# A change to a kernel

A Trainium2 kernel in raw Bass. Each change is traced through the code before it is run; then its result is given, and at the end why.

## The inputs

From the reference program:

~~~python
D_MODEL = 1024
BATCH = 1
SEQ = 1024
DEPTH = 1
HEAD_DIM = 64
D_A = D_MODEL // 4
D_B = 3 * D_MODEL // 8
D_C = 3 * D_MODEL // 8
D_MIX = D_A + D_B + D_C
N_HEADS_A = D_A // HEAD_DIM
N_BLOCKS_B = D_B // HEAD_DIM
N_HEADS_C = D_C // HEAD_DIM
CHUNK = 128
CONV_B = 4
LRU_C = 8.0
LORA_W = 64
LORA_A = 64
LORA_G = 128
D_FF = 2816
CONV_FF = 3
N_MOD = 6
EPS = 1e-6
LN_EPS = 1e-5
GN_EPS = 64e-5
P_A = 2 * D_A
P_B = 2 * D_B
P_C = 3 * D_C + LORA_W + LORA_A + LORA_G
P_IN = P_A + P_B + P_C
_first_inputs = first_inputs
_narrow_inputs = first_inputs
CHUNK_2 = 64
D_MIX_2 = D_MODEL
S5_WIDTH = D_MIX_2 // 2
S5_GROUP = 16
S5_GROUPS = S5_WIDTH // S5_GROUP
S5_STATE = 64
S5_DT_MIN = 0.001
S5_DT_MAX = 0.1
RET_WIDTH = D_MIX_2 - S5_WIDTH
RET_HEADS = 4
RET_DV = RET_WIDTH // RET_HEADS
RET_DK = RET_DV // 2
D_IN = S5_WIDTH + 2 * RET_HEADS * RET_DK + 2 * RET_WIDTH
CONV_W = 3
ROPE_BASE = 10000.0
DEEPNORM_ALPHA = (2.0 * DEPTH) ** 0.25
DEEPNORM_BETA = (8.0 * DEPTH) ** -0.25
def setup_inputs(seed=0):
    out = dict(first_inputs(seed))
    for name, value in second_inputs(seed + 1).items():
        if name != "x":
            out[name + "_2"] = value
    return out
def setup_inputs(seed=0):
    import zlib
    import numpy as np
    out = dict(_drawn_inputs(seed))
    spreads = {}
    factors = {'rwkv_k_k': 2.694, 's5_lambda_re_2': 3.237, 's5_glu_b_2': 8.0, 's5_out_gain_2': 4.303}
    for name, (base, spread) in spreads.items():
        noise = np.random.default_rng([zlib.crc32(name.encode()), seed]).standard_normal(out[name].shape)
        drawn = base * np.exp(spread * noise) if base else spread * noise
        out[name] = __import__('jax').numpy.asarray(drawn.astype(out[name].dtype))
    for name, factor in factors.items():
        out[name] = (out[name] * factor).astype(out[name].dtype)
    return out
~~~

## The kernel

This version passes the check below. Parts that the changes do not touch are left out, as marked.

~~~python
from contextlib import ExitStack
import numpy as np
import concourse.bass as bass
from concourse import mybir
F32 = mybir.dt.float32
BF16 = mybir.dt.bfloat16
F32R = mybir.dt.float32r
I32 = mybir.dt.int32
ALU = mybir.AluOpType
ACT = mybir.ActivationFunctionType
P = 128
D = 1024
S = 1024
# ... lines 14 to 17 left out
EPS = 1e-6
LN_EPS = 1e-5
# ... lines 20 to 40 left out
NVEC = _at
# ... lines 42 to 49 left out
NCONST = _at
# ... lines 51 to 54 left out
        at, n = CONST[name]
# ... lines 56 to 84 left out
    half = 32
# ... lines 86 to 91 left out
def build(nc, a):
    with ExitStack() as ctx:
        sems, counts = {}, {}
        def E(name):
            if name not in sems:
                sems[name] = ctx.enter_context(nc.semaphore(name))
            return sems[name]
        def sb(name, shape, dt=F32):
            return ctx.enter_context(nc.sbuf_tensor(name, shape, dt))
        with nc.sbuf_tensor("work", [P, 47, S], F32) as W:
# ... lines 102 to 109 left out
        par = sb("par", [P, NVEC])
        cst = sb("cst", [P, NCONST])
        sm = sb("small", [P, 320])
# ... lines 113 to 119 left out
        def w(slot):
            if slot >= 48:
                return EX[:, slot - 48, :]
            return W[:, slot, :] if slot < 47 else slot_47[:, :]
        def col(name, i=0, n=1):
            return par[:, COL[name] + i:COL[name] + i + n]
        def const(name):
            at, n = CONST[name]
            return cst[:, at:at + n]
        def small(at, n=1):
            return sm[:, at:at + n]
        def bank(b):
            return PT[b // 2][:, (b % 2) * 512:(b % 2) * 512 + 512]
        MOD, G1, G2, OMM, CLRU, NCLRU, OMKA, EPSC, PMID, PEND, STAT = 0, 48, 56, 64, 76, 80, 84, 88, 92, 116, 140
        RS, KKS, GNS = 220, 232, 248
        X, H = 0, 8
        U, V, T, XR, G, LRU2 = 16, 0, 2, 5, 18, 32
        RR, KK, VV, XWA, XG = 21, 24, 27, 30, 31
        Z, B, GG, BV = 0, 3, (6, 7, 32), (33, 34, 37)
        T1, T2, T3, T4 = 47, 48, 49, 50
        CB, MODRING = 33, 21
        WRAW, HLO = 35, 38
        CA, CB_, CC, CD = (8, 9, 10), (11, 12, 13), (14, 15, 38), (39, 40, 41)
# ... lines 143 to 146 left out
        plan, place, ordinal = [], {}, {}
        n_by = {"act": 0, "dve": 0}
        def use(name, eng):
            n_by[eng] += 1
            place[name] = len(plan)
            ordinal[name] = n_by[eng]
# ... lines 153 to 164 stand in the diff
            use(f"c{j}", "dve")
        BESIDE = (("c1", "c4", "c7"), ("c2", "c5", "c8"), ("o0", "o1", "o2"))
        for i in range(3):
            first, second, third = BESIDE[i]
# ... lines 169 to 184 left out
        for nm in ("ss2", "rb2", "ssf", "rbf"):
# ... lines 186 to 199 left out
        NJOBS2 = len(JOBS2)
        job2 = {nm: n for n, (nm, _) in enumerate(JOBS2)}
        for item in ORDER2:
# ... lines 203 to 209 left out
            else:
                for nm, eng in S5_STEPS[item[0]]:
                    use(f"{nm}{item[1]}", eng)
        for nm, eng in [("sc0", "dve"), ("kt0", "act"), ("sc1", "dve"), ("kt1", "act"), ("sc2", "dve"), ("sc3", "dve"),
# ... lines 214 to 228 stand in the diff
            counts[name] = counts.get(name, 0) + 1
            ins.then_inc(E(name), 1)
            eng.wait_ge(E(name), counts[name])
            return counts[name]
        def filled(eng, name):
            eng.wait_ge(E("pt_filled"), place[name] + 1)
        def emptied(eng, ins, name, who):
            did(eng, ins, f"pt_emptied_{who}")
        def claim(pe, name):
            at = place[name] - 4
# ... lines 239 to 245 stand in the diff
        def p1_raw(n):
            return M27[:, WRAW - 27 + n % 2, :]
        def p1_hi(n):
            return WR[:, n % 3, :]
        def p1_lo(n):
            return M45[:, :, :].rearrange("p a n -> p (a n)").bitcast(BF16)[:, (n % 3) * S:(n % 3) * S + S]
        def hi(slot):
            return HR[:, slot - H, :]
        def top_half(ap):
            return ap.bitcast(BF16)[:, 1::2]
        def lo(slot, i):
            return w(slot + i // 2).bitcast(BF16)[:, (i % 2) * S:(i % 2) * S + S]
        def token_sums(pe, name, src, rhs, n):
            claim(pe, name)
# ... lines 260 to 265 stand in the diff
            pe.wait_ge(E(ready[0]), ready[1])
            for st in range(8):
                ins = pe.matmul(pt(name)[:, st * P:(st + 1) * P], rows(st), const("ident"), start=True, stop=True,
                                skip_group_check=True)
            ins.then_inc(E("pt_filled"), 1)
        def one_row(st):
            return small(RS + st).to_broadcast([P, P])
        def head_rows(pe, name, ready, at):
            claim(pe, name)
            pe.wait_ge(E(ready[0]), ready[1])
            for st in range(8):
                for h in range(2):
                    ins = pe.matmul(pt(name)[h * HD:(h + 1) * HD, st * P:(st + 1) * P],
                                    small(at + 2 * st + h).to_broadcast([P, HD]), const("ident"), start=True, stop=True,
                                    skip_group_check=True)
# ... lines 281 to 284 left out
        def stats_matmuls(pe, name, src, n, weights, ready, per=1):
# ... lines 286 to 294 left out
        def linear(pe, name, weights, rhs_slots, wait=None, ready=None):
# ... lines 296 to 380 left out
            def V_(ins, name="dve_step"):
                return did(dve, ins, name)
# ... lines 383 to 588 left out
        def rstd_act(act, n):
            act.wait_ge(E("rstd_recip"), n)
            did(act, act.activation(small(RS, 8), small(RS, 8), ACT.Sqrt), "rstd_sqrt")
        def rstd_dve(dve, name, scale, eps):
            filled(dve, name)
            did(dve, dve.tensor_scalar(small(RS, 8), pt(name)[:, 0:8], scale, eps, ALU.mult, ALU.add), "pt_emptied_dve")
            did(dve, dve.reciprocal(small(RS, 8), small(RS, 8)), "rstd_recip")
# ... lines 596 to 611 left out
        def after_core_dve(dve):
            def V_(ins, name="dve_step"):
                return did(dve, ins, name)
# ... lines 615 to 617 left out
                V_(dve.tensor_tensor(w(Z + i), w(Z + i), pt(f"gm{i}")[:, :], ALU.subtract), "pt_emptied_dve")
# ... lines 619 to 642 left out
            for k in range(9):
# ... lines 644 to 646 left out
                if k > 0:
                    dve.wait_ge(E("rhs_hi"), 8 + k)
                    V_(dve.scalar_tensor_tensor(lo(HLO, k - 1), w(SQ2[k - 1]), small(MOD + 24 + k - 1),
                                                hi(H + k - 1).bitcast(F32),
                                                ALU.add, ALU.subtract), "rhs_split")
# ... lines 652 to 669 stand in the diff
            return HR[:, k, :] if t == 0 else HR0[:, k, :]
# ... lines 671 to 674 left out
        FH = FT // 2
        WCOLS = FH * P
# ... lines 677 to 679 left out
        def w_hi(n, cols):
            return WR[:, :, :].rearrange("p a n -> p (a n)")[:, (n % 2) * WCOLS:(n % 2) * WCOLS + cols]
        def w_lo(n, cols):
            flat = M45[:, :, :].rearrange("p a n -> p (a n)").bitcast(BF16)
            return flat[:, (n % 2) * WCOLS:(n % 2) * WCOLS + cols]
        def hidden_lo(j):
            return M27[:, j // 2, :].bitcast(BF16)[:, (j % 2) * S:(j % 2) * S + S]
        JOBS = 2 * (2 * FH + 8)
# ... lines 688 to 717 left out
        def ffn_pt(t, n):
            return PT[(FFN_PT[t] + n) % 4]
        def pt_released(at):
            t, half, i = at // JOBS, at % JOBS // (JOBS // 2), at % (JOBS // 2)
            if i < 2 * FH:
                return E("ffn_product" if i % 2 else "ffn_conv"), FT * t + FH * half + i // 2 + 1
            return E("ffn_added"), 16 * t + 8 * half + i - 2 * FH + 1
        def ffn_pe(pe, t):
# ... lines 726 to 749 stand in the diff
                        else:
# ... lines 751 to 760 stand in the diff
                    at = JOBS * t + n
                    pe.wait_ge(E("ffn_w_split"), at + 1)
                    pe.wait_ge(*pt_released(at - 4))
                    for ks in (range(FH - 1), (FH - 1,)):
                        for h in range(2):
                            seq = slice(h * 512, h * 512 + 512)
                            early = m == 0 and h == 0
                            ins = passes(ffn_pt(t, n)[:, seq], n, WCOLS, ks, lambda k: HH[:, k, seq],
                                         lambda k: hidden_lo(k)[:, seq], ks[0] == 0, ks[0] > 0,
                                         (lambda k: pe.wait_ge(E("ffn_hidden"), FT * t + FH * half + k + 1))
# ... lines 771 to 823 left out
        COS_, SIN_, BR, BRS, CLS, TMP = 32, 33, 34, 37, 6, 47
# ... lines 825 to 828 left out
        CL = flat28[:, 0:1152].rearrange("p (g j c) -> p g j c", g=8, j=9)
# ... lines 830 to 843 left out
        KZ, SCS, STB, QX = (28, 29, 30, 31), (32, 33, 37, 34), (5, 6), (22, 23)
        TS, YS, YSLO, YRLO = (38, 39, 40, 41), (16, 17, 18, 19), 38, 28
        RVS = GNS
# ... lines 847 to 869 left out
        def mixer2_sp(sp):
            def load(n):
                if n < NJOBS2:
                    if n < 2:
                        sp.wait_ge(E("ffn_w_split"), JOBS)
                    else:
                        sp.wait_ge(E("w_split"), NJOBS1 + n - 1)
                    sp.dma_start(p2_raw(n), p2_src(n)).then_inc(E(f"w_in{n % 2}"), 16)
# ... lines 878 to 881 left out
            sp.wait_ge(E("ffn_w_used"), JOBS)
            sp.dma_start(w(SCOEF)[:, 512:640], a["s5_cols"]).then_inc(E("s5_in"), 16)
            sp.dma_start(NROW, a["n_row"]).then_inc(E("s5_in"), 16)
            for k in range(8):
                if k < 7:
                    sp.wait_ge(E("x2"), k + 1)
# ... lines 888 to 900 stand in the diff
                        sp.wait_ge(E("pt_emptied_act"), ordinal[f"b2u{q}"])
# ... lines 902 to 911 left out
            sp.dma_start(W[:, GLUW:GLUW + 2, :], a["w_glu"]).then_inc(E("glu_in"), 16)
            filled(sp, "b2g3")
# ... lines 914 to 920 stand in the diff
            ffn_sp(sp, 1, a["w_up_2"], a["w_down_2"])
            for k in range(8):
                sp.wait_ge(E("x4_ready"), k + 1)
                sp.dma_start(a["out"][:, k, :], w(H + k)).then_inc(E("out"), 16)
            sp.wait_ge(E("out"), 128)
        def mixer2_pool(pool):
            def G_(ins, name="pool_step"):
                return did(pool, ins, name)
            def split_lo(n):
                if n < NJOBS2:
                    pool.wait_ge(E("w_hi"), NJOBS1 + n + 1)
                    G_(pool.tensor_tensor(p1_lo(n), p2_raw(n), p1_hi(n).bitcast(F32), ALU.subtract), "w_split")
# ... lines 933 to 953 left out
            def outputs(q):
                if q > 0:
                    pool.wait_ge(E("pt_filled"), place[f"yy{q - 1}"] + 1)
                dst = CL[:, :, 1:9, :]
# ... lines 958 to 961 left out
                dst = view(CLS)
                G_(pool.tensor_tensor(dst, bc(C2, q), pw(PWR, q, False, 1), ALU.mult))
                G_(pool.tensor_tensor(view(TMP), bc(C1, q), pw(PWI, q, False, 1), ALU.mult))
# ... lines 965 to 981 stand in the diff
                elif it[0] == "B" and it[1] < 3:
# ... lines 983 to 989 stand in the diff
                return pe.matmul(o, l, r, start=start, stop=stop, skip_group_check=True)
            def three(o, whi, wlo, xhi, xlo, first, last):
# ... lines 992 to 996 left out
            def proj2(it):
# ... lines 998 to 1000 left out
                for h in range(2):
                    seq = slice(h * 512, h * 512 + 512)
# ... lines 1003 to 1009 left out
                ins.then_inc(E("pt_filled"), 1)
            def first_pair():
                for n in range(2):
# ... lines 1013 to 1019 stand in the diff
                            ins = three(pt(f"b2u{n}")[:, seq], *weights(n, k), hi(H + k)[:, seq], lo(HLO, k)[:, seq],
                                        k == 0, k == 7)
                        if k == 7:
                            ins.then_inc(E("pt_filled"), 1)
            def values(r):
                for v in (2 * r, 2 * r + 1):
                    claim(pe, f"b2v{v}")
                for kp in range(4):
                    n = job2[f"V{r}k{kp}"]
                    pe.wait_ge(E("w_split"), NJOBS1 + n + 1)
                    for s in range(4):
                        tok = slice((4 * r + s) * P, (4 * r + s + 1) * P)
# ... lines 1032 to 1163 left out
            pe.wait_ge(E("pt_emptied_act"), ordinal["roB1"])
            for h in range(4):
                stats_matmuls(pe, f"rm{h}", SCS[h], 1, const("ones"), None)
            ones = const("ones")[:, 0:1]
# ... lines 1168 to 1178 stand in the diff
                token_rows(pe, f"rr{h}", ("ret_sqrt", h + 1), lambda st, h=h: small(RVS + 8 * h + st).to_broadcast([P, P]))
            def out_part(part, y_hi, y_lo, split):
                for m in range(8):
                    n = job2[f"p{part}{m // 2}"]
                    claim(pe, f"p{m}{part}")
                    if m % 2 == 0:
                        pe.wait_ge(E("w_split"), NJOBS1 + n + 1)
                    for h in range(2):
                        seq = slice(h * 512, h * 512 + 512)
# ... lines 1188 to 1197 left out
                    ins.then_inc(E("pt_filled"), 1)
            out_part("a", lambda k: HR0[:, k, :], lambda k: lo(YSLO, k), "y_s5_split")
            out_part("b", lambda k: HR0[:, 4 + k, :], lambda k: lo(YRLO, k), "y_ret_split")
            for t, sq, base in ((1, range(26, 34), 24), (2, range(0, 8), 32)):
# ... lines 1202 to 1214 stand in the diff
        def mixer2_act(act):
            def A_(dst, src, func, name, **kw):
                return did(act, act.activation(dst, src, func, **kw), name)
            TWO_PI = 6.283185
            ys = a["y_scratch"].rearrange("(g c) (s n) -> s c g n", c=16, s=8)
            def split_hi(n):
                if n < NJOBS2:
                    act.wait_ge(E(f"w_in{n % 2}"), 16 * ((NJOBS1 + 9 - n % 2) // 2 + n // 2 + 1))
                    A_(p1_hi(n), p2_raw(n), ACT.Copy, "w_hi")
            act.wait_ge(E("ffn_w_used"), JOBS)
# ... lines 1225 to 1309 left out
            for h in range(4):
                act.wait_ge(E("pt_emptied_dve"), ordinal[f"rm{h}"])
                A_(w(KZ[h]), w(SCS[h]), ACT.Square, "ret_squares")
# ... lines 1313 to 1324 stand in the diff
                    act.wait_ge(E("y_s5"), m + 1)
                else:
                    act.wait_ge(E("pt_emptied_dve"), ordinal["rs5"])
# ... lines 1328 to 1334 left out
            for t, sq in ((1, range(26, 34)), (2, range(0, 8))):
                for k in range(8):
                    if k < 7:
                        act.wait_ge(E("centered"), 7 * (t - 1) + k + 1)
# ... lines 1339 to 1344 stand in the diff
                        act.wait_ge(E("ln_scaled"), 7 * (t - 1) + k + 1)
                    else:
                        act.wait_ge(E("pt_emptied_dve"), ordinal[f"rl{t}"])
# ... lines 1348 to 1352 left out
        def mixer2_dve(dve):
            def V_(ins, name="dve_step"):
                return did(dve, ins, name)
# ... lines 1356 to 1409 left out
            def tables(q):
# ... lines 1411 to 1419 left out
                V_(dve.tensor_scalar(t, w(SIN_), 0.25, None, ALU.add))
# ... lines 1421 to 1426 stand in the diff
                    continue
# ... lines 1428 to 1436 left out
                    V_(dve.tensor_tensor(s, s, p, ALU.add), "pt_emptied_dve")
# ... lines 1438 to 1443 left out
                    V_(dve.tensor_tensor(w(TP), w(TP), pt(f"tp{q}")[:, :], ALU.add), "pt_emptied_dve")
# ... lines 1445 to 1449 left out
                    V_(dve.tensor_tensor(w(GS), pt(f"xx{q}")[:, :], w(COS_), ALU.mult), "pt_emptied_dve")
                    filled(dve, f"xs{q}")
                    V_(dve.tensor_tensor(w(BRS), pt(f"xs{q}")[:, :], w(SIN_), ALU.mult), "pt_emptied_dve")
# ... lines 1453 to 1501 left out
            dve.wait_ge(E("pt_emptied_act"), ordinal["glu3"])
# ... lines 1503 to 1507 left out
            def variance(h):
                filled(dve, f"rv{h}")
# ... lines 1510 to 1519 stand in the diff
                if m < 4:
                    V_(dve.scalar_tensor_tensor(w(YS[m]).rearrange("p (n s) -> p s n", s=8),
# ... lines 1522 to 1537 left out
            for m in range(8):
                filled(dve, f"p{m}a")
                dve.wait_ge(E(f"x_in{3 * (m // 4)}"), 32 if m >= 4 else 48)
                V_(dve.scalar_tensor_tensor(w(H + m), w(H + m), ALPHA, pt(f"p{m}a")[:, :], ALU.mult, ALU.add), "pt_emptied_dve")
            for m in range(8):
                filled(dve, f"p{m}b")
                V_(dve.tensor_tensor(w(H + m), w(H + m), pt(f"p{m}b")[:, :], ALU.add), "pt_emptied_dve")
                add_x(dve, 0, m)
            for t in (1, 2):
                filled(dve, f"lm{t}")
# ... lines 1548 to 1554 stand in the diff
                                                ALU.mult), "ln_scaled" if k < 7 else "pt_emptied_dve")
# ... lines 1556 to 1562 left out
                    ffn_dve(dve, 1, "ffn_conv_w_2", None, ALPHA)
# ... lines 1564 to 1580 stand in the diff
                    sp.wait_ge(E("mod_head"), 16)
# ... lines 1582 to 1584 left out
                sp.dma_start(W[:, at:at + 4, :], a["w_mod"][:, 16 + 4 * g:20 + 4 * g, :])                    .then_inc(E(f"mod_tail_in{g % 2}"), 16)
# ... lines 1586 to 1605 left out
        def _(pool):
            for n in range(NJOBS1):
                pool.wait_ge(E("w_hi"), n + 1)
                did(pool, pool.tensor_tensor(p1_lo(n), p1_raw(n), p1_hi(n).bitcast(F32), ALU.subtract), "w_split")
            core_pool(pool)
            pool.wait_ge(E("pt_emptied_dve"), ordinal["f4"])
            ffn_pool(pool, 0)
            mixer2_pool(pool)
            pool.wait_ge(E("pt_filled"), place["p7b"] + 1)
            ffn_pool(pool, 1)
# ... lines 1616 to 1628 stand in the diff
                if 0 in halves:
                    claim(pe, name)
                    pe.wait_ge(E("w_split"), n + 1)
# ... lines 1632 to 1639 stand in the diff
                        pe.matmul(out, top_half(p1_hi(n))[:, k * P:k * P + P], lo(HLO, k)[:, seq], start=False, stop=False,
                                  skip_group_check=True)
                    for k in range(8):
                        ins = pe.matmul(out, p1_lo(n)[:, k * P:k * P + P], top_half(hi(H + k)[:, seq]), start=False,
# ... lines 1644 to 1687 stand in the diff
            for j in (9, 10, 0, 3, 6):
# ... lines 1689 to 1702 left out
            for i in range(3):
                first, second, third = BESIDE[i]
# ... lines 1705 to 1717 left out
            after_core_pe(pe)
# ... lines 1719 to 1758 stand in the diff
            for i in range(3):
                filled(act, f"xr{i}")
# ... lines 1761 to 1833 left out
        def _(dve):
# ... lines 1835 to 1859 stand in the diff
            V_(dve.tensor_tensor(small(CLRU, 3), small(NCLRU, 3), col("lru_lambda", 0, 3), ALU.max), "lam_abs")
# ... lines 1861 to 1895 left out
                V_(dve.tensor_tensor(vv, vv, w(T + 1)[:, at:at + 256].unsqueeze(1).to_broadcast([P, 8, 256]), op), "v_normed")
# ... lines 1897 to 1925 left out
            V_(dve.tensor_tensor(small(MOD + 16, 32), small(MOD + 16, 32), col("b_mod", 16, 32), ALU.add), "dve_step")
# ... lines 1927 to 1960 left out
                V_(dve.tensor_scalar(small(KKS, 16), pt(f"kks{i}")[:, 0:16], 1e-24, None, ALU.max), "pt_emptied_dve")
                V_(dve.reciprocal(small(KKS, 16), small(KKS, 16)), "kk_recip")
                filled(dve, f"kkb{i}")
                V_(dve.tensor_tensor(kk, kk, pt(f"kkb{i}")[:, :], ALU.mult), "pt_emptied_dve")
# ... lines 1965 to 1978 left out
                V_(dve.tensor_tensor(w(BV[i]), pt(f"bon{i}")[:, :], v, ALU.mult), "pt_emptied_dve")
# ... lines 1980 to 1991 left out
    cols = np.concatenate([rows(g["s5_lambda_re_2"][0]), rows(g["s5_lambda_im_2"][0]), spread(g["s5_log_step_2"][0]),
                           np.tile(g["s5_d_2"][0].reshape(S5_G, 16).T, (8, 1))], 1)
    bc = np.concatenate([stack(bre, bim), stack(bim, bre), stack(cre, cim), stack(cim, cre)], 1).reshape(P, 2, 1024)
    w_in = g["w_in_2"][0]
# ... lines 1996 to 2027 left out
    w_in = g["w_in"][0]
# ... lines 2029 to 2031 left out
        "w_in": tiles(w_in), "w_v": w_in[:, 256:512].reshape(8, P, 256).transpose(1, 0, 2).reshape(P, 2, 1024),
# ... lines 2033 to 2052 left out
~~~

## The check

Each version is built for the chip and then run in the instruction-level simulator with its race detector on. The run must end, and the outputs must be finite and agree with the reference within bounds. A version can fail by a data race, a semaphore race, a deadlock, NaN or inf, wrong values, a read of memory that it has not written, or a refusal by the build. The simulator fills memory that was never written with NaN and refuses most reads of bytes that still belong to an earlier tile. The race detector takes semaphore waits and drains, with what follows from them, as order. Queue order serves between TensorE's matmuls and transposes, except in the row-tile case below; on another engine it does not order a compute instruction's write after an earlier compute instruction's read, whatever the distance. It also counts as data races, when nothing orders them, two engines on one PSUM bank and 32-partition quadrant, reads included; two matmuls from different row tiles of one tiling mode into one bank and quadrant; and two Pool instructions in which different Q7 cores both read or both write the same 16 partitions, the cores being counted from each operand's start partition. A wait on an engine's compute instruction covers its earlier compute instructions. Most reads of SBUF or PSUM bytes last written under another tensor's name are refused, padding included.

## Change 1, to the kernel above

~~~diff
--- before.py
+++ after.py
@@ -153,12 +153,14 @@
             plan.append((name, eng))
         def pt(name):
             return PT[place[name] % 4]
-        for nm, eng in [("ss1", "dve"), ("rb1", "dve"), ("uA0", "act"), ("vA0", "act"), ("vA1", "act"), ("uA1", "act"),
-                        ("xr0", "dve"), ("xr1", "dve"), ("xr2", "dve"),
-                        ("mx00", "dve"), ("mx01", "dve"), ("mx10", "dve"), ("mx11", "dve")]:
+        for nm, eng in [("ss1", "act"), ("cs1", "dve"), ("rb1", "dve"), ("uA0", "act"), ("uA1", "act"), ("vA0", "act"),
+                        ("vA1", "act"), ("xr0", "dve"), ("xr1", "dve"), ("xr2", "dve")]:
             use(nm, eng)
         for i in range(3):
             use(f"yg{i}", "act")
+            if i == 0:
+                for nm in ("mx00", "mx01", "mx10", "mx11"):
+                    use(nm, "dve")
             use(f"ra{i}", "act")
             use(f"ix{i}", "act")
         for j in (9, 10, 0, 3, 6):
@@ -214,15 +216,16 @@
                         ("glu0", "act"), ("glu1", "act"), ("glu2", "act"), ("glu3", "act"),
                         ("roA0", "act"), ("roA1", "act"), ("kv0", "dve"), ("kv1", "dve"), ("roB0", "act"), ("roB1", "act"),
                         ("rm0", "dve"), ("rm1", "dve"), ("rm2", "dve"), ("rm3", "dve"), ("rv0", "dve"), ("rv1", "dve"),
-                        ("ss5", "dve"), ("rv2", "dve"), ("rv3", "dve"), ("rs5", "dve"),
-                        ("rr0", "dve"), ("rr1", "dve"), ("rr2", "dve"), ("rr3", "dve")]:
+                        ("rv2", "dve"), ("ss5", "dve"), ("rv3", "dve"), ("rs5", "dve"), ("rr0", "dve"), ("rr1", "dve"),
+                        ("rr2", "dve"), ("rr3", "dve")]:
             use(nm, eng)
         for part in "ab":
             for m in range(8):
                 use(f"p{m}{part}", "dve")
         for t in (1, 2):
             use(f"lm{t}", "dve")
-            use(f"lv{t}", "dve")
+            use(f"lv{t}", "act")
+            use(f"lc{t}", "dve")
             use(f"rl{t}", "dve")
         FFN_PT = [place[nm] + 1 for nm in ("rb2", "rl1")]
         def did(eng, ins, name):
@@ -239,7 +242,7 @@
             if at >= 0:
                 other, who = plan[at]
                 pe.wait_ge(E(f"pt_emptied_{who}"), ordinal[other])
-        JOBS1 = [("uA0", 0), ("vA1", None), ("vA1", None), ("uA1", 1)] + [(f"xr{i}", 4 + i) for i in range(3)] + [
+        JOBS1 = [("uA0", 0), ("uA1", 1), ("vA1", None), ("vA1", None)] + [(f"xr{i}", 4 + i) for i in range(3)] + [
             (f"yg{i}", 7 + i) for i in range(3)] + [(f"c{j}", 10 + j) for j in (9, 10, 0, 3, 6, 1, 4, 7, 2, 5, 8)]
         NJOBS1 = len(JOBS1)
         job1 = {nm: n for n, (nm, _) in enumerate(JOBS1)}
@@ -260,6 +263,25 @@
             for st in range(8):
                 ins = pe.matmul(pt(name)[:, n * st:n * st + n], src[:, st * P:(st + 1) * P], rhs, start=True, stop=True,
                                 skip_group_check=True)
+            ins.then_inc(E("pt_filled"), 1)
+        ROW = 47
+        def row_sums(pe, name, src, counts):
+            claim(pe, name)
+            for k, s in enumerate(src):
+                pe.wait_ge(E("squares"), counts[k])
+                for h in range(2):
+                    ins = pe.matmul(pt(name)[0:1, h * 512:h * 512 + 512], const("ones")[:, 0:1],
+                                    w(s)[:, h * 512:h * 512 + 512], start=(k == 0), stop=(k == 7), skip_group_check=True)
+            ins.then_inc(E("pt_filled"), 1)
+        def row_kept(act, name):
+            filled(act, name)
+            emptied(act, act.activation(w(ROW)[0:1, :], pt(name)[0:1, :], ACT.Copy), name, "act")
+        def row_columns(pe, name, row):
+            claim(pe, name)
+            pe.wait_ge(E("pt_emptied_act"), ordinal[row])
+            for st in range(8):
+                ins = pe.matmul(pt(name)[:, st:st + 1], w(ROW)[0:1, st * P:(st + 1) * P], const("ones")[0:1, 0:1],
+                                start=True, stop=True, skip_group_check=True)
             ins.then_inc(E("pt_filled"), 1)
         def token_rows(pe, name, ready, rows):
             claim(pe, name)
@@ -652,18 +674,13 @@
             ffn_dve(dve, 0, "ffn_conv_w", lambda m: small(MOD + 40 + m), None)
             rstd_dve(dve, "ssf", 1.0 / D, EPS)
             filled(dve, "rbf")
-            for k in range(9):
-                if k < 8:
-                    V_(dve.scalar_tensor_tensor(w(X + k), w(X + k), col("norm_final", k), pt("rbf")[:, :], ALU.mult, ALU.mult),
-                       "x2" if k < 7 else "pt_emptied_dve")
-                if k > 0:
-                    dve.wait_ge(E("rhs_hi"), 16 + k)
-                    V_(dve.tensor_tensor(lo(HLO, k - 1), w(X + k - 1), hi(H + k - 1).bitcast(F32), ALU.subtract), "rhs_split")
+            for k in range(8):
+                V_(dve.scalar_tensor_tensor(w(X + k), w(X + k), col("norm_final", k), pt("rbf")[:, :], ALU.mult, ALU.mult),
+                   "x2" if k < 7 else "pt_emptied_dve")
         def add_square(dve, squares, base, k):
             if k >= 1:
                 dve.wait_ge(E("squares"), base + k + 1)
                 did(dve, dve.tensor_tensor(w(squares[0]), w(squares[0]), w(squares[k]), ALU.add), "square_sums")
-        X_ORDER = (0, 1, 4, 5, 2, 3, 6, 7)
         XSUM = (23, 38)
         XB = (X, H)
         def x_hi(t, k):
@@ -726,24 +743,42 @@
             def claim_first(n):
                 other, who = plan[FFN_PT[t] - 4 + n]
                 pe.wait_ge(E(f"pt_emptied_{who}"), ordinal[other])
-            def passes(out, n, cols, ks, x_hi, x_lo, first, last, wait=None):
+            def passes(out, n, cols, ks, rhs_hi, rhs_lo, first, last, wait=None):
                 for k in ks:
                     if wait:
                         wait(k)
-                    pe.matmul(out, w_hi(n, cols)[:, k * P:k * P + P], x_hi(k), start=first and k == ks[0], stop=False,
+                    pe.matmul(out, w_hi(n, cols)[:, k * P:k * P + P], rhs_hi(k), start=first and k == ks[0], stop=False,
                               skip_group_check=True)
                 for k in ks:
-                    pe.matmul(out, top_half(w_hi(n, cols))[:, k * P:k * P + P], x_lo(k), start=False, stop=False,
+                    pe.matmul(out, top_half(w_hi(n, cols))[:, k * P:k * P + P], rhs_lo(k), start=False, stop=False,
                               skip_group_check=True)
                 for k in ks:
-                    ins = pe.matmul(out, w_lo(n, cols)[:, k * P:k * P + P], top_half(x_hi(k)), start=False,
+                    ins = pe.matmul(out, w_lo(n, cols)[:, k * P:k * P + P], top_half(rhs_hi(k)), start=False,
                                     stop=last and k == ks[-1], skip_group_check=True)
                 return ins
+            def first_pair(t):
+                for n in range(2):
+                    pe.wait_ge(E("ffn_w_split"), JOBS * t + n + 1)
+                    claim_first(n)
+                for k in range(8):
+                    pe.wait_ge(E("rhs_split"), 8 + 8 * t + k + 1)
+                    for n in range(2):
+                        for h in range(2):
+                            seq = slice(h * 512, h * 512 + 512)
+                            ins = passes(ffn_pt(t, n)[:, seq], n, D, (k,), lambda k: x_hi(t, k)[:, seq],
+                                         lambda k: lo(HLO, k)[:, seq], k == 0, k == 7)
+                        if k == 7:
+                            ins.then_inc(E("ffn_w_used"), 1)
             n = 0
             for half in range(2):
                 for j in range(FH):
                     for g in range(2):
                         at = JOBS * t + n
+                        if half == 0 and j == 0:
+                            if g == 0:
+                                first_pair(t)
+                            n += 1
+                            continue
                         pe.wait_ge(E("ffn_w_split"), at + 1)
                         if n >= 4:
                             pe.wait_ge(*pt_released(at - 4))
@@ -751,10 +786,8 @@
                             claim_first(n)
                         for h in range(2):
                             seq = slice(h * 512, h * 512 + 512)
-                            early = half == 0 and j == 0 and g == 0 and h == 0
                             ins = passes(ffn_pt(t, n)[:, seq], n, D, range(8), lambda k: x_hi(t, k)[:, seq],
-                                         lambda k: lo(HLO, k)[:, seq], True, True,
-                                         (lambda k: pe.wait_ge(E("rhs_split"), 8 + 16 * t + k + 1)) if early else None)
+                                         lambda k: lo(HLO, k)[:, seq], True, True)
                         ins.then_inc(E("ffn_w_used"), 1)
                         n += 1
                 for m in range(8):
@@ -888,13 +921,14 @@
                 else:
                     sp.wait_ge(E("pt_emptied_dve"), ordinal["rbf"])
                 sp.dma_start(a["x2_scratch"][:, k, :], w(X + k)).then_inc(E("x2_out"), 16)
+            load(2)
             for it in ORDER2:
                 if isinstance(it, str):
                     for n in jobs_of(it):
-                        load(n + 2)
+                        load(n + 3)
                 if it == "u0":
                     sp.wait_ge(E("x2_out"), 128)
-                    sp.wait_ge(E("rhs_split"), 16 + 8)
+                    sp.wait_ge(E("x2_split"), 8)
                     sp.dma_start(w(RETC)[:, 0:768], a["ret"]).then_inc(E("ret_in"), 16)
                 if it == "q0":
                     for q in range(4):
@@ -914,7 +948,7 @@
             for h in range(2):
                 sp.dma_start(W[:, H + 4 * h:H + 4 * h + 4, :], a["x2_scratch"][:, 4 * h:4 * h + 4, :])\
                     .then_inc(E(f"x_in{3 * h}"), 16)
-            for n in range(job2["pa2"], NJOBS2):
+            for n in range(job2["pa3"], NJOBS2):
                 load(n)
             sp.wait_ge(E("y_ret_split"), 4)
             sp.wait_ge(E("w_split"), NJOBS1 + NJOBS2)
@@ -965,17 +999,21 @@
                 G_(pool.tensor_tensor(dst, dst, view(TMP), ALU.subtract), "cls_ready")
             split_lo(0)
             split_lo(1)
+            for k in range(8):
+                pool.wait_ge(E("rhs_hi"), 16 + k + 1)
+                G_(pool.tensor_tensor(lo(HLO, k), w(X + k), hi(H + k).bitcast(F32), ALU.subtract), "x2_split")
             pool.wait_ge(E("ffn_w_used"), JOBS)
             G_(pool.memset(BPAD, 0.0))
+            split_lo(2)
             pool.wait_ge(E("x2_out"), 128)
-            pool.wait_ge(E("rhs_split"), 16 + 8)
+            pool.wait_ge(E("x2_split"), 8)
             G_(pool.memset(w(P1), 0.0), "s5_zeroed")
             G_(pool.memset(w(P2), 0.0), "s5_zeroed")
             for it in ORDER2:
                 if isinstance(it, str):
                     for n in jobs_of(it):
-                        split_lo(n + 2)
-                    if it == "u3":
+                        split_lo(n + 3)
+                    if it == "u2":
                         pool.wait_ge(E("s5_coefs"), 1)
                         inputs(0)
                         outputs(0)
@@ -983,7 +1021,7 @@
                     inputs(it[1] + 1)
                 elif it[0] == "C" and it[1] < 3:
                     outputs(it[1] + 1)
-            for n in range(job2["pa2"], NJOBS2):
+            for n in range(job2["pa3"], NJOBS2):
                 split_lo(n)
         def mixer2_pe(pe):
             def mm(o, l, r, start=True, stop=True):
@@ -1013,7 +1051,7 @@
                     claim(pe, f"b2u{n}")
                     pe.wait_ge(E("w_split"), NJOBS1 + n + 1)
                 for k in range(8):
-                    pe.wait_ge(E("rhs_split"), 16 + k + 1)
+                    pe.wait_ge(E("x2_split"), k + 1)
                     for n in range(2):
                         for h in range(2):
                             seq = slice(h * 512, h * 512 + 512)
@@ -1168,11 +1206,10 @@
             def variance(h):
                 pe.wait_ge(E("ret_squares"), h + 1)
                 token_sums(pe, f"rv{h}", w(KZ[h]), ones, 1)
-            variance(0)
-            variance(1)
+            for h in range(3):
+                variance(h)
             pe.wait_ge(E("s5_sums"), 3)
             token_sums(pe, "ss5", w(YS[0]), ones, 1)
-            variance(2)
             variance(3)
             token_rows(pe, "rs5", ("rstd_sqrt", 4), one_row)
             for h in range(4):
@@ -1202,13 +1239,8 @@
                 if t == 2:
                     pe.wait_ge(E("ffn_added"), 32)
                 stats_matmuls(pe, f"lm{t}", [XSUM[t - 1]], 1, const("ones"), ("x_sums", 7 * t - 1))
-                claim(pe, f"lv{t}")
-                for k in range(8):
-                    pe.wait_ge(E("squares"), base + k + 1)
-                    for st in range(8):
-                        ins = pe.matmul(pt(f"lv{t}")[:, st:st + 1], w(sq[k])[:, st * P:(st + 1) * P], ones,
-                                        start=(k == 0 and st == 0), stop=(k == 7 and st == 7), skip_group_check=True)
-                ins.then_inc(E("pt_filled"), 1)
+                row_sums(pe, f"lv{t}", sq, range(base + 1, base + 9))
+                row_columns(pe, f"lc{t}", f"lv{t}")
                 token_rows(pe, f"rl{t}", ("rstd_sqrt", 4 + t), one_row)
                 if t == 1:
                     ffn_pe(pe, 1)
@@ -1313,12 +1345,10 @@
             for m in range(4):
                 act.wait_ge(E("s5_gated"), m + 1)
                 A_(w(YS[m]), w(TS[m]), ACT.Square, "s5_squares")
-            act.wait_ge(E("ret_recip"), 2)
-            for h in range(2):
-                A_(small(RVS + 8 * h, 8), small(RVS + 8 * h, 8), ACT.Sqrt, "ret_sqrt")
-            rstd_act(act, 4)
-            act.wait_ge(E("ret_recip"), 4)
-            for h in range(2, 4):
+            for h in range(4):
+                if h == 3:
+                    rstd_act(act, 4)
+                act.wait_ge(E("ret_recip"), h + 1)
                 A_(small(RVS + 8 * h, 8), small(RVS + 8 * h, 8), ACT.Sqrt, "ret_sqrt")
             for m in range(4):
                 if m < 3:
@@ -1339,6 +1369,7 @@
                     else:
                         act.wait_ge(E("pt_emptied_dve"), ordinal[f"lm{t}"])
                     A_(w(sq[k]), w(H + k), ACT.Square, "squares")
+                row_kept(act, f"lv{t}")
                 rstd_act(act, 4 + t)
                 for k in range(8):
                     if k < 7:
@@ -1421,6 +1452,7 @@
                 V_(dve.tensor_scalar(w(GS), t, RND, RND, ALU.add, ALU.subtract))
                 V_(dve.tensor_tensor(t, t, w(GS), ALU.subtract), "s5_table_args")
             dve.wait_ge(E("x2_out"), 128)
+            dve.wait_ge(E("x2_split"), 8)
             tables(0)
             for it in ORDER2:
                 if isinstance(it, str):
@@ -1510,10 +1542,9 @@
                 V_(dve.tensor_scalar(small(RVS + 8 * h, 8), pt(f"rv{h}")[:, 0:8], 1.0 / P, LN_EPS, ALU.mult, ALU.add),
                    "pt_emptied_dve")
                 V_(dve.reciprocal(small(RVS + 8 * h, 8), small(RVS + 8 * h, 8)), "ret_recip")
-            variance(0)
-            variance(1)
+            for h in range(3):
+                variance(h)
             rstd_dve(dve, "ss5", 1.0 / 512, LN_EPS)
-            variance(2)
             variance(3)
             filled(dve, "rs5")
             for m in range(5):
@@ -1548,7 +1579,7 @@
                 for k in range(8):
                     V_(dve.scalar_tensor_tensor(w(H + k), pt(f"lm{t}")[:, :], -1.0 / D, w(H + k), ALU.mult, ALU.add),
                        "centered" if k < 7 else "pt_emptied_dve")
-                rstd_dve(dve, f"lv{t}", 1.0 / D, LN_EPS)
+                rstd_dve(dve, f"lc{t}", 1.0 / D, LN_EPS)
                 filled(dve, f"rl{t}")
                 for k in range(8):
                     V_(dve.scalar_tensor_tensor(w(H + k), w(H + k), col(f"ln{t}_g_2", k), pt(f"rl{t}")[:, :], ALU.mult,
@@ -1564,17 +1595,14 @@
         block = ctx.enter_context(nc.Block())
         @block.sync
         def _(sp):
-            for q in range(2):
-                sp.dma_start(W[:, X + 2 * q:X + 2 * q + 2, :], a["xT"][:, 2 * q:2 * q + 2, :]).then_inc(E(f"x_in{q}"), 16)
             sp.dma_start(w(CB), a["c_rows"]).then_inc(E("c_in"), 16)
-            for q in (0, 2):
-                sp.dma_start(W[:, 16 + 4 * q:20 + 4 * q, :] if q < 1 else W[:, 24:28, :],
-                             a["w_mod"][:, 4 * q:4 * q + 4, :]).then_inc(E(f"mod_in{q}"), 16)
+            for q in (2, 3, 0):
+                sp.dma_start(W[:, 16 + 4 * q:20 + 4 * q, :], a["w_mod"][:, 4 * q:4 * q + 4, :]).then_inc(E(f"mod_in{q}"), 16)
             def load(n):
                 nm, at = JOBS1[n]
                 if n >= 2:
                     sp.wait_ge(E("w_split"), n - 1)
-                src = a["w_v"][:, n - 1, :] if at is None else a["w_in"][at]
+                src = a["w_v"][:, n - 2, :] if at is None else a["w_in"][at]
                 sp.dma_start(p1_raw(n), src).then_inc(E(f"w_in{n % 2}"), 16)
             def load_mod(g):
                 if g == 0:
@@ -1616,13 +1644,8 @@
         @block.tensor
         def _(pe):
             pe.wait_ge(E("par_in"), 16)
-            claim(pe, "ss1")
-            for n, k in enumerate(X_ORDER):
-                pe.wait_ge(E("squares"), n + 1)
-                for st in range(8):
-                    ins = pe.matmul(pt("ss1")[:, st:st + 1], w(H + k)[:, st * P:(st + 1) * P], const("ones")[:, 0:1],
-                                    start=(n == 0 and st == 0), stop=(n == 7 and st == 7), skip_group_check=True)
-            ins.then_inc(E("pt_filled"), 1)
+            row_sums(pe, "ss1", range(H, H + 8), range(1, 9))
+            row_columns(pe, "cs1", "ss1")
             token_rows(pe, "rb1", ("rstd_sqrt", 1), one_row)
             def proj(name, halves=(0, 1)):
                 n = job1[name]
@@ -1632,8 +1655,6 @@
                 for h in halves:
                     out, seq = pt(name)[:, h * 512:h * 512 + 512], slice(h * 512, h * 512 + 512)
                     for k in range(8):
-                        if n == 0 and h == 0:
-                            pe.wait_ge(E("rhs_split"), k + 1)
                         pe.matmul(out, p1_hi(n)[:, k * P:k * P + P], hi(H + k)[:, seq], start=(k == 0), stop=False,
                                   skip_group_check=True)
                     for k in range(8):
@@ -1644,44 +1665,62 @@
                                         stop=(k == 7), skip_group_check=True)
                 if 1 in halves:
                     ins.then_inc(E("pt_filled"), 1)
-            proj("uA0")
+            for n in range(2):
+                claim(pe, f"uA{n}")
+                pe.wait_ge(E("w_split"), n + 1)
+            for k in range(8):
+                pe.wait_ge(E("rhs_split"), k + 1)
+                for n in range(2):
+                    for h in range(2):
+                        out, seq = pt(f"uA{n}")[:, h * 512:h * 512 + 512], slice(h * 512, h * 512 + 512)
+                        pe.matmul(out, p1_hi(n)[:, k * P:k * P + P], hi(H + k)[:, seq], start=(k == 0), stop=False,
+                                  skip_group_check=True)
+                        pe.matmul(out, top_half(p1_hi(n))[:, k * P:k * P + P], lo(HLO, k)[:, seq], start=False, stop=False,
+                                  skip_group_check=True)
+                        ins = pe.matmul(out, p1_lo(n)[:, k * P:k * P + P], top_half(hi(H + k)[:, seq]), start=False,
+                                        stop=(k == 7), skip_group_check=True)
+                    if k == 7:
+                        ins.then_inc(E("pt_filled"), 1)
             for g in range(2):
                 claim(pe, f"vA{g}")
                 if g == 0:
-                    pe.wait_ge(E("w_split"), 3)
+                    pe.wait_ge(E("w_split"), 4)
                 for t in range(4):
                     tok = slice((4 * g + t) * P, (4 * g + t + 1) * P)
                     out = pt(f"vA{g}")[:, t * 256:t * 256 + 256]
                     for k in range(8):
                         cols = slice((k % 4) * 256, (k % 4) * 256 + 256)
-                        pe.matmul(out, hi(H + k)[:, tok], p1_hi(1 + k // 4)[:, cols], start=(k == 0), stop=False,
+                        pe.matmul(out, hi(H + k)[:, tok], p1_hi(2 + k // 4)[:, cols], start=(k == 0), stop=False,
                                   skip_group_check=True)
                     for k in range(8):
                         cols = slice((k % 4) * 256, (k % 4) * 256 + 256)
-                        pe.matmul(out, lo(HLO, k)[:, tok], top_half(p1_hi(1 + k // 4))[:, cols], start=False, stop=False,
+                        pe.matmul(out, lo(HLO, k)[:, tok], top_half(p1_hi(2 + k // 4))[:, cols], start=False, stop=False,
                                   skip_group_check=True)
                     for k in range(8):
                         cols = slice((k % 4) * 256, (k % 4) * 256 + 256)
-                        ins = pe.matmul(out, top_half(hi(H + k)[:, tok]), p1_lo(1 + k // 4)[:, cols], start=False,
+                        ins = pe.matmul(out, top_half(hi(H + k)[:, tok]), p1_lo(2 + k // 4)[:, cols], start=False,
                                         stop=(k == 7), skip_group_check=True)
                 ins.then_inc(E("pt_filled"), 1)
-            for name in ("uA1", "xr0", "xr1", "xr2"):
+            for name in ("xr0", "xr1", "xr2"):
                 proj(name)
-            for i in range(2):
-                for hh in range(2):
-                    nm = f"mx{i}{hh}"
-                    claim(pe, nm)
-                    if i == 0 and hh == 0:
-                        pe.wait_ge(E("v_normed"), 2)
-                        pe.wait_ge(E("spatial_masked"), 1)
-                    for st in range(8):
-                        ins = pe.matmul(pt(nm)[:, st * P:(st + 1) * P],
-                                        W[:, V:V + 2, :].rearrange("p a (b n) -> p (a b) n", n=256)[:, st, i * P:(i + 1) * P],
-                                        w(T)[:, (2 * i + hh) * P:(2 * i + hh + 1) * P], start=True, stop=True,
-                                        skip_group_check=True)
-                    ins.then_inc(E("pt_filled"), 1)
+            def mix(i, hh):
+                nm = f"mx{i}{hh}"
+                claim(pe, nm)
+                if i == 0 and hh == 0:
+                    pe.wait_ge(E("v_normed"), 2)
+                    pe.wait_ge(E("spatial_masked"), 1)
+                for st in range(8):
+                    ins = pe.matmul(pt(nm)[:, st * P:(st + 1) * P],
+                                    W[:, V:V + 2, :].rearrange("p a (b n) -> p (a b) n", n=256)[:, st, i * P:(i + 1) * P],
+                                    w(T)[:, (2 * i + hh) * P:(2 * i + hh + 1) * P], start=True, stop=True,
+                                    skip_group_check=True)
+                ins.then_inc(E("pt_filled"), 1)
             for i in range(3):
                 proj(f"yg{i}")
+                if i == 0:
+                    for pair in range(2):
+                        for hh in range(2):
+                            mix(pair, hh)
                 for g, nm in enumerate(("ra", "ix")):
                     linear(pe, f"{nm}{i}", lambda k, g=g, i=i: lru_w[:, g, i, :], [XR + i],
                            lambda i=i: (pe.wait_ge(E("pt_emptied_dve"), ordinal[f"xr{i}"]), pe.wait_ge(E("lru_w_in"), 16)))
@@ -1719,40 +1758,39 @@
             mixer2_pe(pe)
         @block.scalar
         def _(act):
-            for q in (2, 3):
+            for q in range(4):
                 act.dma_start(W[:, X + 2 * q:X + 2 * q + 2, :], a["xT"][:, 2 * q:2 * q + 2, :]).then_inc(E(f"x_in{q}"), 16)
-            act.dma_start(cst[:, :], a["const"]).then_inc(E("par_in"), 16)
-            for q in (1, 3):
-                act.dma_start(W[:, 16 + 4 * q:20 + 4 * q, :], a["w_mod"][:, 4 * q:4 * q + 4, :]).then_inc(E(f"mod_in{q}"), 16)
-                if q == 1:
-                    act.dma_start(par[:, :], a["vectors"]).then_inc(E("vec_in"), 16)
+                if q == 0:
+                    act.dma_start(cst[:, :], a["const"]).then_inc(E("par_in"), 16)
+            act.dma_start(par[:, :], a["vectors"]).then_inc(E("vec_in"), 16)
+            act.dma_start(W[:, 20:24, :], a["w_mod"][:, 4:8, :]).then_inc(E("mod_in1"), 16)
             def split_hi(n):
                 if n < NJOBS1:
                     act.wait_ge(E(f"w_in{n % 2}"), 16 * (n // 2 + 1))
                     did(act, act.activation(p1_hi(n), p1_raw(n), ACT.Copy), "w_hi")
-            for n, k in enumerate(X_ORDER):
+            act.wait_ge(E("c_in"), 16)
+            did(act, act.activation(w(CB), w(CB), ACT.Silu), "c_act")
+            for k in range(8):
                 act.wait_ge(E(f"x_in{k // 2}"), 16)
                 did(act, act.activation(w(H + k), w(X + k), ACT.Square), "squares")
-                if n == 3:
-                    act.wait_ge(E("c_in"), 16)
-                    did(act, act.activation(w(CB), w(CB), ACT.Silu), "c_act")
+            row_kept(act, "ss1")
             rstd_act(act, 1)
             split_hi(0)
+            split_hi(1)
             for k in range(8):
                 if k < 7:
                     act.wait_ge(E("h_scaled"), k + 1)
                 else:
                     act.wait_ge(E("pt_emptied_dve"), ordinal["rb1"])
                 did(act, act.activation(hi(H + k), w(X + k), ACT.Identity, bias=small(MOD + k)), "rhs_hi")
-            split_hi(1)
             split_hi(2)
             def tile_done(name):
                 if name == "vA1":
-                    split_hi(4)
                     split_hi(5)
+                    split_hi(6)
                 elif name in job1:
                     split_hi(job1[name] + 3)
-            for nm, dst in (("uA0", U), ("vA0", V), ("vA1", V + 1), ("uA1", U + 1)):
+            for nm, dst in (("uA0", U), ("uA1", U + 1), ("vA0", V), ("vA1", V + 1)):
                 filled(act, nm)
                 emptied(act, act.activation(w(dst), pt(nm)[:, :], ACT.Gelu_apprx_tanh), nm, "act")
                 tile_done(nm)
@@ -1835,25 +1873,33 @@
             def V_(ins, name="dve_step"):
                 return did(dve, ins, name)
             dve.wait_ge(E("c_act"), 1)
-            for n, q in enumerate((0, 1, 3, 2)):
+            def mod_head(q):
                 dve.wait_ge(E(f"mod_in{q}"), 16)
                 for m in range(4 * q, 4 * q + 4):
                     V_(dve.tensor_tensor_reduce(w(16 + m), w(16 + m), w(CB), 1.0, 0.0, ALU.mult, ALU.add, small(MOD + m)),
                        "mod_head")
-                if n == 1:
-                    rstd_dve(dve, "ss1", 1.0 / D, EPS)
+                if q < 2:
+                    V_(dve.tensor_tensor(small(MOD + 4 * q, 4), small(MOD + 4 * q, 4), col("b_mod", 4 * q, 4), ALU.add))
+            def scaled(k):
+                V_(dve.scalar_tensor_tensor(w(X + k), w(X + k), small(G1 + k), pt("rb1")[:, :], ALU.mult, ALU.mult),
+                   "h_scaled" if k < 7 else "pt_emptied_dve")
+            mod_head(2)
+            mod_head(3)
             dve.wait_ge(E("vec_in"), 16)
-            V_(dve.tensor_tensor(small(MOD, 16), small(MOD, 16), col("b_mod", 0, 16), ALU.add))
+            V_(dve.tensor_tensor(small(MOD + 8, 8), small(MOD + 8, 8), col("b_mod", 8, 8), ALU.add))
             V_(dve.scalar_tensor_tensor(small(G1, 8), small(MOD + 8, 8), 1.0, col("norm_mix", 0, 8), ALU.add, ALU.mult))
+            rstd_dve(dve, "cs1", 1.0 / D, EPS)
+            mod_head(0)
             filled(dve, "rb1")
-            for k in range(9):
-                if k < 8:
-                    V_(dve.scalar_tensor_tensor(w(X + k), w(X + k), small(G1 + k), pt("rb1")[:, :], ALU.mult, ALU.mult),
-                       "h_scaled" if k < 7 else "pt_emptied_dve")
-                if k > 0:
-                    dve.wait_ge(E("rhs_hi"), k)
-                    V_(dve.scalar_tensor_tensor(lo(HLO, k - 1), w(X + k - 1), small(MOD + k - 1), hi(H + k - 1).bitcast(F32),
-                                                ALU.add, ALU.subtract), "rhs_split")
+            for k in range(4):
+                scaled(k)
+            mod_head(1)
+            for k in range(8):
+                if k < 4:
+                    scaled(k + 4)
+                dve.wait_ge(E("rhs_hi"), k + 1)
+                V_(dve.scalar_tensor_tensor(lo(HLO, k), w(X + k), small(MOD + k), hi(H + k).bitcast(F32), ALU.add,
+                                            ALU.subtract), "rhs_split")
             V_(dve.tensor_scalar(small(OMM, 11), col("rwkv_mu", 0, 11), -1.0, 1.0, ALU.mult, ALU.add))
             V_(dve.tensor_scalar(small(OMKA, 3), col("rwkv_k_a", 0, 3), -1.0, 1.0, ALU.mult, ALU.add))
             V_(dve.tensor_scalar(small(NCLRU, 3), col("lru_lambda", 0, 3), -1.0, None, ALU.mult))
~~~

### Trace

1. Hunks in order.
- Tile plan: `ss1` becomes act; `cs1` is new; uA0, uA1, vA0, vA1 are reordered; the mx tiles follow yg0; rv2 goes before ss5; `lv{t}` becomes act; `lc{t}` is new.
- JOBS1: uA1 becomes job 1, vA jobs 2 and 3.
- New `row_sums`, `row_kept`, `row_columns`, using slot 47.
- The x2 split leaves DVE.
- FFN: `passes` parameters are renamed and `first_pair` is added.
- SP and Pool: `load(2)`/`split_lo(2)`, then n+3; `x2_split`; u3 becomes u2; pa2 becomes pa3.
- PE waits `x2_split`; the variances are reordered; row sums serve lv.
- ACT sqrt order and `row_kept`; a DVE wait for `x2_split`.
- Start: DMA queues, PE uA pair, `mix`, ACT order, DVE `mod_head`/`scaled`.

2. Plan indices: ss1 0, cs1 1, rb1 2, uA0 3, uA1 4, vA0 5, vA1 6, xr0 to xr2 7 to 9, yg0 10, mx00 to mx11 11 to 14, ra0 15, ix0 16. ACT empties ss1, uA0, uA1, vA0, vA1, the order of its tuple list. DVE empties cs1 (1), then rb1 (2), as `rstd_dve(dve, "cs1", ...)` precedes `filled(dve, "rb1")`. mx11 claims index 10, yg0, an ACT tile. Could ACT wait on the mx products before yg0? ACT's body there is left out; nothing printed makes it do so.

3. Row sums. Output is `pt(name)[0:1, h*512:...]`, one bank per h; `start=(k == 0)` comes once per bank, so no bits of a live group are cleared. ones [128,1] is stationary with a 512-column moving operand: legal. ACT copies PSUM row 0 into `w(ROW)[0:1, :]` after `filled`. `row_columns` waits `pt_emptied_act` at ordinal 1 for ss1; K=1, M=128, N=1. Eight starts hit one bank, each clearing its has_written bits, but the Trainium skill's PSUM page says only bits, not data, are cleared, and each column is one complete matmul. Only row 0 of slot 47 is read, and it was written under the same name. All eight use row tile 0, so no two different row tiles meet. Column st holds tokens st*128 onward, the layout `rstd_dve` reads from 0:8.

4. Is slot 47 free when ACT writes it? At the start no printed line uses it. For lv1, TMP = 47 was Pool scratch; `cls_ready` follows its last printed use, and ACT has come through `pt_emptied_dve` of lm1, long downstream. For lv2, ACT follows lm2, behind `ffn_added` 32; lc1's reads precede rl1, hence FFN 1. Closed on printed lines.

5. Joint uA. PE waits `w_split` 1 and 2; ACT runs `split_hi(0)`, `split_hi(1)` after `rstd_act(act, 1)`, and neither needs the projection. For k = 0, 3, 7 the wait is `rhs_split` 1, 4, 8. Each bank starts at k=0 and stops on the last k=7 matmul. The increment sits inside the n loop, giving two for two tiles. uA0 frees WR slot 0 for job 3, uA1 slot 1 for job 4; vA reads jobs 2 and 3 (slots 2 and 0) after `w_split` 4; vA1 then frees them for 5 and 6. `a["w_v"][:, n - 2, :]` gives 0 and 1. Consistent.

6. DVE head. `mod_head(2)`, `mod_head(3)` fill MOD+8 to +15 without the bias; after `vec_in` it is added and G1 formed. `mod_head(0)` adds its bias before `scaled(0..3)`; `mod_head(1)` before `scaled(4)`. ACT's bias read of MOD+4 follows `h_scaled` 5. `mod_head` reaches 16 without needing any weight load, so SP's `wait_ge(E("mod_head"), 16)` closes. DMA slots: q=2 gives 24:28, q=3 gives 28:32, q=1 20:24. All four semaphores are fed once.

7. `rhs_split` totals: 8 for phase 1, 16 after FFN 0's input, then FFN 1's ends at 24. The wait `8 + 8 * t + k + 1` gives 9 to 16 and 17 to 24. Good. `rhs_hi` is still advanced by ACT in x2, so Pool's 17 to 24 exist.

8. FFN `first_pair`: both claims precede the work. For t=1, FFN_PT is rl1+1, so n=0 claims lm1 and n=1 lv1 (act), both emptied before `rhs_split` 17. n=2 and n=3 claim lc1 and rl1 in the general path. For t=0, claims 0 and 1 fall on the tiles two and three before rb2, ahead of ss2. `continue` advances n to 2. `ffn_w_used` gets two increments in order. Weight ring n%2 holds both tiles at once.

9. Pool x2 split. X+k was written by DVE, seen by ACT, and `rhs_hi` carries that to Pool; the old HLO readers finished with FFN 0. Later overwriters: memsets and the ret load wait `x2_split` 8, DVE waits it before `tables(0)`, PE takes `k + 1`. Could DVE's earlier left-out lines touch X? They precede its `x2_out` wait, which the passing kernel needed too. Any ACT write of X relying on an early DVE signal would lie in left-out lines.

10. Prefetch by three. `load(n+3)` waits for `w_split` of job n+1, which Pool did at item n-2, so raw ring 2 holds. `split_lo(n+3)` writes lo slot n%3, still read by job n; it first waits `w_hi` of n+3, and ACT's write of `p1_hi` in the same ring of 3 must itself follow job n. u2 now follows `split_lo(5)`, exactly what u3 followed before. Range pa3 matches one job more. Does `split_lo(2)` before the zeroing memsets deadlock? Only if ACT's `split_hi(2)` waits on `s5_zeroed`; that place is left out.

11. Retention variances: plan, PE and DVE all run rv0, rv1, rv2, ss5, rv3, rs5. Claims: rv2 on rm2, ss5 on rm3, rv3 on rv0, rs5 on rv1. ACT takes sqrt 0, 1, 2, then `rstd_act(act, 4)`, then 3, in the order DVE signals. No cycle.

12. Weighing: every printed count, slot and claim closes. The riskiest new access is Pool's read of X+k against later overwriters, closed by `dve.wait_ge(E("x2_split"), 8)` and its fellows on SP, Pool and PE. What remains is left-out ACT ordering around `split_hi(2)` and yg0. The forecast is that the version passes.

Verdict before the run: it passes the check (chance of passing: 77 in 100).

### Result

The version passed the check. It also gave the right result on a Trainium2 chip.

## Why change 1 passed

A near version deadlocked:

~~~text
DeadlockException: Deadlock detected!
simulate(): machine quiescent with 8 timeline(s) still parked — deadlock:
  Core 0: ACT waits for DVE, DVE waits for ACT.
  Core 0: ACT is stuck at I-15685 (Activation, kernel.py:1249): pt_emptied_dve (Sem119) is 90 and must be >= 92. DVE I-19140 (TensorScalarPtr, kernel.py:1560) would add 1, but comes 2 instructions after I-19137, where DVE is stuck; 25 more instructions would add to it.
  Core 0: DVE is stuck at I-19137 (TensorTensor, kernel.py:1556): y_s5_hi (Sem245) is 3 and must be >= 4. ACT I-15685 (Activation, kernel.py:1249) would add 1, but ACT is stuck at it.
[cut]
~~~

From that version to this one:

~~~diff
--- before.py
+++ after.py
@@ -217,5 +217,5 @@
                         ("roA0", "act"), ("roA1", "act"), ("kv0", "dve"), ("kv1", "dve"), ("roB0", "act"), ("roB1", "act"),
                         ("rm0", "dve"), ("rm1", "dve"), ("rm2", "dve"), ("rm3", "dve"), ("rv0", "dve"), ("rv1", "dve"),
-                        ("rv2", "dve"), ("rv3", "dve"), ("ss5", "dve"), ("rr0", "dve"), ("rr1", "dve"), ("rs5", "dve"),
+                        ("rv2", "dve"), ("ss5", "dve"), ("rv3", "dve"), ("rs5", "dve"), ("rr0", "dve"), ("rr1", "dve"),
                         ("rr2", "dve"), ("rr3", "dve")]:
             use(nm, eng)
@@ -1207,11 +1207,11 @@
                 pe.wait_ge(E("ret_squares"), h + 1)
                 token_sums(pe, f"rv{h}", w(KZ[h]), ones, 1)
-            for h in range(4):
+            for h in range(3):
                 variance(h)
             pe.wait_ge(E("s5_sums"), 3)
             token_sums(pe, "ss5", w(YS[0]), ones, 1)
+            variance(3)
+            token_rows(pe, "rs5", ("rstd_sqrt", 4), one_row)
             for h in range(4):
-                if h == 2:
-                    token_rows(pe, "rs5", ("rstd_sqrt", 4), one_row)
                 token_rows(pe, f"rr{h}", ("ret_sqrt", h + 1), lambda st, h=h: small(RVS + 8 * h + st).to_broadcast([P, P]))
             def out_part(part, y_hi, y_lo, split):
@@ -1347,7 +1347,8 @@
                 A_(w(YS[m]), w(TS[m]), ACT.Square, "s5_squares")
             for h in range(4):
+                if h == 3:
+                    rstd_act(act, 4)
                 act.wait_ge(E("ret_recip"), h + 1)
                 A_(small(RVS + 8 * h, 8), small(RVS + 8 * h, 8), ACT.Sqrt, "ret_sqrt")
-            rstd_act(act, 4)
             for m in range(4):
                 if m < 3:
@@ -1542,7 +1543,8 @@
                    "pt_emptied_dve")
                 V_(dve.reciprocal(small(RVS + 8 * h, 8), small(RVS + 8 * h, 8)), "ret_recip")
-            for h in range(4):
+            for h in range(3):
                 variance(h)
             rstd_dve(dve, "ss5", 1.0 / 512, LN_EPS)
+            variance(3)
             filled(dve, "rs5")
             for m in range(5):
~~~

The easiest place to break is the retention tail, because `pt_emptied_dve` is one counter and `ordinal[...]` assumes that DVE empties its tiles in plan order. ACT waits there with `act.wait_ge(E("pt_emptied_dve"), ordinal["rs5"])`. The passing plan reads rv2, ss5, rv3, rs5, rr0. DVE follows it: three variances, `rstd_dve(dve, "ss5", ...)`, `variance(3)`, then rs5. So rs5 is one more than rv3 in both the plan and the count.

The near version placed rs5 after rr0 and rr1 in the plan and on PE, while DVE still did `filled(dve, "rs5")` and its work before them. The ordinal was therefore two too high: ACT needed 92 while the count stood at 90. The count of 90 fits rs5 having been emptied already, with rr0 and rr1 still to come (likely, as the emptying line is left out). DVE meanwhile waited for `y_s5_hi` to reach 4, which only the blocked ACT instruction could add.

The rule, that a shared counter stands for a tile only if emptying order equals plan order, comes from the code; the message shows the cycle.

The trace in hindsight. Step 11 decided it: "Plan, PE and DVE all run rv0, rv1, rv2, ss5, rv3, rs5", and its four claims recount correctly. It did not quote ACT's `ordinal["rs5"]` wait or name `y_s5_hi`, the two ends of the near version's cycle, and step 12 gave the greatest risk to the x2 split instead. Steps 2 and 10 left ACT's yg0 order and its `split_hi(2)` open on left-out lines; the pass settles that neither deadlocks in the simulator. Steps 4, 7 and 9 also lean on left-out lines, for slot 47, for the x2 `rhs_hi` increments and for earlier uses of X.

To carry over. When tiles are reordered in a plan whose ordinals are awaited on one shared counter per engine, check that the emptying engine's own order equals the plan for every reordered tile. Then follow each wait on such an ordinal to see whether the emptier in turn waits on that waiter.
